# A change to a kernel

A Trainium2 kernel in raw Bass for eight cores. Each change is traced through the code before it is run; then its result is given, and at the end why.

## The inputs

From the reference program:

~~~python
D_MODEL = 1024
BATCH = 1
SEQ = 256
DEPTH = 1
HEAD_DIM = 64
N_HEADS_DIL = 8
N_HEADS_SB = 8
D_DIL = N_HEADS_DIL * HEAD_DIM
D_SB = N_HEADS_SB * HEAD_DIM
D_MIX = D_DIL + D_SB
DIL_PATTERNS = ((128, 1), (512, 4), (2048, 16))
Q_BLOCK = 128
ROPE_THETA = 500000.0
ROPE_DIM = HEAD_DIM // 4
N_MEM = 256
MEM_HEADS = 4
MEM_HEAD_DIM = 128
D_MEM_ATTN = MEM_HEADS * MEM_HEAD_DIM
PEER_HEADS = 8
PEER_NKEYS = 128
PEER_N_EXPERTS = PEER_NKEYS * PEER_NKEYS
PEER_DKEY = 256
PEER_TOPK = 16
PEER_TOKEN_BLOCK = 128
EPS = 1e-6
POS_OFFSET_MAX = 1024
kernel_name = "hybrid_dilated_stickbreaking_peer_block"
_drawn_inputs = setup_inputs
def setup_inputs(seed: int = 0) -> dict:
    key = jax.random.key(seed)
    ks = jax.random.split(key, 24)
    f32 = jnp.float32
    def nrm(k, shape, scale):
        return jax.random.normal(k, shape, f32) * scale
    def gain(k, shape):
        return 1.0 + 0.02 * jax.random.normal(k, shape, f32)
    x = jax.random.normal(ks[0], (BATCH, SEQ, D_MODEL), f32)
    mem = jax.random.normal(ks[1], (BATCH, N_MEM, D_MODEL), f32)
    offset = jax.random.randint(ks[2], (BATCH, 1), 0, POS_OFFSET_MAX, dtype=jnp.int32)
    positions = (offset + jnp.arange(SEQ, dtype=jnp.int32)[None, :]).astype(jnp.int32)
    return {
        "x": x,
        "mem": mem,
        "positions": positions,
        "norm_mix_g": gain(ks[3], (DEPTH, D_MODEL)),
        "w_in": nrm(ks[4], (DEPTH, D_MODEL, 3 * D_MIX), D_MODEL ** -0.5),
        "qnorm_g_dil": gain(ks[5], (DEPTH, HEAD_DIM)),
        "knorm_g_dil": gain(ks[6], (DEPTH, HEAD_DIM)),
        "out_norm_g_dil": gain(ks[7], (DEPTH, D_DIL)),
        "out_norm_g_sb": gain(ks[8], (DEPTH, D_SB)),
        "w_out": nrm(ks[9], (DEPTH, D_MIX, D_MODEL), D_MIX ** -0.5),
        "norm_mem_g": gain(ks[10], (DEPTH, D_MODEL)),
        "norm_memtok_g": gain(ks[11], (DEPTH, D_MODEL)),
        "w_q_mem": nrm(ks[12], (DEPTH, D_MODEL, D_MEM_ATTN), D_MODEL ** -0.5),
        "w_kv_mem": nrm(ks[13], (DEPTH, D_MODEL, 2 * D_MEM_ATTN), D_MODEL ** -0.5),
        "qnorm_g_mem": gain(ks[14], (DEPTH, MEM_HEAD_DIM)),
        "knorm_g_mem": gain(ks[15], (DEPTH, MEM_HEAD_DIM)),
        "w_o_mem": nrm(ks[16], (DEPTH, D_MEM_ATTN, D_MODEL), D_MEM_ATTN ** -0.5),
        "norm_ffn_g": gain(ks[17], (DEPTH, D_MODEL)),
        "w_q_peer": nrm(ks[18], (DEPTH, D_MODEL, PEER_HEADS * PEER_DKEY), D_MODEL ** -0.5),
        "peer_sub_keys": nrm(ks[19], (DEPTH, PEER_HEADS, 2, PEER_NKEYS, PEER_DKEY // 2), (PEER_DKEY // 2) ** -0.5),
        "peer_u": nrm(ks[20], (DEPTH, PEER_N_EXPERTS, D_MODEL), D_MODEL ** -0.5),
        "peer_v": nrm(ks[21], (DEPTH, PEER_N_EXPERTS, D_MODEL), 0.25),
    }
def setup_inputs(seed=0):
    import zlib
    import numpy as np
    out = dict(_drawn_inputs(seed))
    spreads = {}
    factors = {'qnorm_g_dil': 4.009,
     'knorm_g_dil': 4.029,
     'out_norm_g_dil': 4.088,
     'out_norm_g_sb': 4.352,
     'norm_mem_g': 8.0,
     'norm_memtok_g': 8.0,
     'qnorm_g_mem': 8.0,
     'knorm_g_mem': 8.0,
     'norm_ffn_g': 30.22}
    for name, (base, spread) in spreads.items():
        noise = np.random.default_rng([zlib.crc32(name.encode()), seed]).standard_normal(out[name].shape)
        drawn = base * np.exp(spread * noise) if base else spread * noise
        out[name] = __import__('jax').numpy.asarray(drawn.astype(out[name].dtype))
    for name, factor in factors.items():
        out[name] = (out[name] * factor).astype(out[name].dtype)
    return out
~~~

## The kernel

This version passes the check below. Parts that the changes do not touch are left out, as marked.

~~~python
from contextlib import ExitStack
import numpy as np
import concourse.bass as bass
import concourse.mybir as mybir
F32 = mybir.dt.float32
F32R = mybir.dt.float32r
I32 = mybir.dt.int32
U32 = mybir.dt.uint32
ALU = mybir.AluOpType
ACT = mybir.ActivationFunctionType
AX = mybir.AxisListType.X
CORES = 8
P = 128
D = 1024
SEQ = 256
OWN = SEQ // CORES
REP = P // OWN
PARTS = 2 * OWN
NT = SEQ // P
KD = D // P
HD = 64
NH = 8
ROPE = HD // 4
HALF = ROPE // 2
MH, MHD = 4, 128
PH, TOPK = 8, 16
NKEY = 128
EPS = 1e-6
EARLY = [(0, 1, 0, 8), (1, 1, 0, 4), (2, 2, 0, 2), (4, 4, 0, 1)]
LATE = [(0, 1, 8, 8), (1, 1, 4, 4), (2, 2, 2, 3), (4, 4, 1, 2), (8, 8, 0, 1)]
NEARLY = sum(n * m for _, n, _, m in EARLY)
NCAND = NEARLY + sum(n * m for _, n, _, m in LATE)
assert all(any(a <= i < a + n and b <= j < b + m for a, n, b, m in EARLY + LATE)
           for i in range(TOPK) for j in range(TOPK) if (i + 1) * (j + 1) <= TOPK)
def placed(blocks, first):
    sizes = [n * m for _, n, _, m in blocks]
    return [(block, first + sum(sizes[:i])) for i, block in enumerate(blocks)]
EARLY, LATE = placed(EARLY, 0), placed(LATE, NEARLY)
WINDOWS, DILATIONS = (128, 512, 2048), (1, 4, 16)
LOWEST = -3.0e38
MASKED = -1.0e30
TWO_PI_PARTS = (6.28125, 0.0019340515136718750, float(2 * np.pi - 6.28125 - 0.0019340515136718750))
MAGIC = 1.5 * 2.0 ** 23
PI_SAFE = 3.1415925
(Q_B, K_B, K_A, Q_A, V_B, V_A, K_MEM, OUT0, OUT1, V_MEM, Q_MEM, O_MEM, PEER0, PEER1, PEER2, PEER3) = range(16)
ORDER = [(u, a) for u in (K_B, Q_B, K_A, Q_A) for a in range(2)]
ORDER += [(u, a) for u in (V_B, V_A, K_MEM) for a in range(2)]
ORDER += [(u, a) for a in (1, 0) for u in (OUT0, OUT1)]
ORDER += [(V_MEM, 0), (Q_MEM, 0), (Q_MEM, 1), (V_MEM, 1)]
ORDER += [(u, a) for u in (O_MEM, PEER0, PEER1, PEER2, PEER3) for a in range(2)]
PLACE = {half: n for n, half in enumerate(ORDER)}
NW = len(ORDER)
WHALF = 2048
WSLOTS = 6
HI_SLOTS = 5
SPLIT = range(NW - 2)
DVE_LO = [1, 3, 4, 7, 8, 17, 18, 21, 23, 25, 27, 29]
POOL_LO = [n for n in SPLIT if n not in DVE_LO]
COLS = 2 * TOPK
GROUP = 4
SPANS = [(j, j + GROUP) for j in range(0, COLS - GROUP, GROUP)] + [(j, j + 2) for j in range(COLS - GROUP, COLS, 2)]
SPAN_OF = {j: m for m, (first, last) in enumerate(SPANS) for j in range(first, last)}
GATHERS = [("u", j) for j in range(GROUP)]
for j in range(COLS):
    GATHERS += [("u", j + GROUP)] * (j + GROUP < COLS) + [("v", j)]
GATHERS[-14:] = [("u", 27), ("v", 23), ("u", 28), ("v", 24), ("v", 25), ("u", 29), ("v", 26), ("u", 30), ("v", 27),
                 ("v", 28), ("u", 31), ("v", 29), ("v", 30), ("v", 31)]
assert len(set(GATHERS)) == 2 * COLS
PICKED = [0, 1, 2] + list(range(GROUP, COLS + 1, GROUP))
BETWEEN = 1
GATHER_AT = {what: n for n, what in enumerate(GATHERS)}
FIRST_SLOTS = 8
GSLOTS = FIRST_SLOTS + WSLOTS * 2
CONST = {}
_at = 0
for _name, _n in (("same_token", OWN), ("taps", SEQ),
                  ("untapped", SEQ), ("earlier", NT * OWN), ("not_earlier", NT * OWN), ("later", NT * SEQ),
                  ("iota_cand", NCAND)):
    CONST[_name] = slice(_at, _at + _n)
    _at += _n
NCONST = _at
class Signal:
    def __init__(self, sem):
        self.sem, self.n = sem, 0
    def on(self, ins):
        ins.then_inc(self.sem, 1)
        self.n += 1
        return self.n
def hybrid_layer(nc, x, mem, pos, weights, keys, ffn_gain_row, cols, head_gains, consts, u_rows, v_rows, out):
    with ExitStack() as ctx:
        def sb(name, shape, dt=F32):
            return ctx.enter_context(nc.sbuf_tensor(name, shape, dt))
        def sem(name):
            return ctx.enter_context(nc.semaphore(name))
        def room_twice(name, width, parts):
            typed, end = [], 0
            with ExitStack() as room:
                for part, first, n in parts:
                    if first > end:
                        room.enter_context(nc.sbuf_tensor(f"before_{part}", [P, first - end], F32))
                    typed.append(room.enter_context(nc.sbuf_tensor(part, [P, n], F32R)))
                    end = first + n
            return sb(name, [P, width]), typed
        X0 = WSLOTS * WHALF
        room, (*ring_lo, x_hi, x_lo, m_hi, m_lo) = room_twice(
            "room", X0 + 4 * KD * SEQ,
            [(f"ring_lo{s}", s * WHALF, WHALF) for s in range(WSLOTS)]
            + [(name, X0 + i * KD * SEQ, KD * SEQ) for i, name in enumerate(("x_hi", "x_lo", "m_hi", "m_lo"))])
        ring = [room[:, s * WHALF:(s + 1) * WHALF] for s in range(WSLOTS)]
        x_hi, x_lo, m_hi, m_lo = (part[:].rearrange("p (k t) -> p k t", k=KD) for part in (x_hi, x_lo, m_hi, m_lo))
        gathered = [room[:, (X0 + s * D if s < FIRST_SLOTS else (s - FIRST_SLOTS) * D):][:, 0:D] for s in range(GSLOTS)]
        w_hi = [sb(f"w_hi{s}", [P, WHALF], F32R) for s in range(HI_SLOTS)]
        own = sb("own", [P, KD, 2, OWN], F32R)
        own_mem = sb("own_mem", [P, MH, 2, OWN], F32R)
# ... lines 115 to 126 left out
        def constant(name):
            return const[:, CONST[name]]
# ... lines 129 to 133 left out
        later_r = sb("later_r", [P, NT * SEQ], F32R)
        iota_cand = constant("iota_cand")
        eps = sb("eps", [P, 1])
        gain = sb("gain", [P, 2 + 5 * KD + HALF + P])
# ... lines 138 to 155 left out
        PAIR = P + 2 * OWN
        BLOCK = P + OWN
# ... lines 158 to 164 left out
        def places():
            at_ = [0]
            def take(*shape):
                n = int(np.prod(shape))
                at_[0] += n
                assert at_[0] <= stage.shape[1], at_[0]
                part = stage[:, at_[0] - n:at_[0]]
                names = [f"d{i}" for i in range(len(shape))]
                return part.rearrange(f"p ({' '.join(names)}) -> p {' '.join(names)}", **dict(zip(names, shape)))
            return take
        take = places()
# ... lines 176 to 183 left out
        scores = take(2, 2, NKEY)
        top_val, top_id = take(2, 2, TOPK), take(2, 2, TOPK)
        top_pos = take(2, 2, TOPK).bitcast(U32)
        cand_val, cand_id = take(2, NCAND), take(2, NCAND)
        best, best_at = take(2, TOPK), take(2, TOPK)
        best_pos = take(2, TOPK).bitcast(U32)
        qp_pad = take(2, 2, 4, BLOCK)
        expert, gate = take(2, TOPK), take(2, TOPK)
        match = junk[:, 0:TOPK * NCAND].rearrange("p (k c) -> p k c", k=TOPK)
        expert_i = sb("expert_i", [P, 2, TOPK], I32)
        dots = sb("dots", [P, COLS])
        acts = sb("acts", [P, COLS])
        spread = k_memt.rearrange("p c t -> p (c t)").rearrange("p (j t) -> p j t", t=OWN)
        ps = ctx.enter_context(nc.psum_tensor("ps", [P, 8, 512], F32))
        def bank(b, n=1):
            return ps[:, b:b + n, :].rearrange("p b n -> p (b n)")
# ... lines 200 to 243 left out
        cand_grid_ready = sem("cand_grid_ready")
        experts_ready, best_centred, gates_exp = sem("experts_ready"), sem("best_centred"), sem("gates_exp")
        gather_done = [sem(f"gather_done{s}") for s in range(GSLOTS)]
        dots_done, gelu_done, spread_ready, v_used = (
            sem("dots_done"), sem("gelu_done"), sem("spread_ready"), sem("v_used"))
        out_ready, stored = sem("out_ready"), sem("stored")
        dve_step, act_step, pool_step = sem("dve_step"), sem("act_step"), sem("pool_step")
        block = ctx.enter_context(nc.Block())
        def hi_of(n):
            return w_hi[n % HI_SLOTS][:].rearrange("p (k n) -> p k n", k=4)
        def lo_of(n):
            return ring_lo[n % WSLOTS][:].rearrange("p (k n) -> p k n", k=4)
        def raw_of(n):
            return ring[n % WSLOTS].rearrange("p (k n) -> p k n", k=4)
        def w_done(u, a=1):
            return PLACE[u, a] + 1
        def pair_sums(engine, dst, src, pairs, at_):
            a, n, b, m = pairs
            return engine.tensor_tensor(dst[:, at_:at_ + n * m].rearrange("p (a b) -> p a b", a=n),
                                        src[:, 0, a:a + n].unsqueeze(2).broadcast_to([P, n, m]),
                                        src[:, 1, b:b + m].unsqueeze(1).broadcast_to([P, n, m]), ALU.add)
        def group_out(b, par):
            rows = slice(par * HD, (par + 1) * HD)
            return ps[rows, b, 0:8 * OWN].rearrange("p (c q t) -> p c q t", c=4, q=2)[:, :, par, :]
        PART_OF = {Q_B: 0, Q_A: 1, OUT0: 0, OUT1: 1, Q_MEM: 0, PEER0: 0, PEER1: 1, PEER2: 0, PEER3: 1}
        BANK_OF = {Q_B: 4, Q_A: 4, OUT0: 0, OUT1: 3, Q_MEM: 0, PEER0: 6, PEER1: 7, PEER2: 1, PEER3: 2}
        STICK_BANK = {OUT0: 4, OUT1: 5}
        @block.sync
        def _(sp):
            def load_weights(first, last):
                for n in range(first, last):
                    if n >= WSLOTS:
                        sp.wait_ge(w_used, n - WSLOTS + 1)
                    sp.dma_start(ring[n % WSLOTS], weights[n]).then_inc(w_loaded[n % WSLOTS], 16)
# ... lines 278 to 299 left out
        def _(pool):
            step = Signal(pool_step)
            def chain(ins):
                pool.wait_ge(pool_step, step.on(ins))
            pool.memset(eps[:], EPS).then_inc(eps_ready, 1)
            pool.memset(ones[:], 1.0).then_inc(pads_ready, 1)
# ... lines 306 to 320 left out
            for pairs, at_ in EARLY:
                if pairs[1] > 1 and pairs[3] > 1:
                    pair_sums(pool, cand_id[:, 0], top_id[:, 0], pairs, at_).then_inc(cand_grid_ready, 1)
            for n, (table, j) in enumerate(GATHERS):
                if table == "u" and j in PICKED:
                    pool.wait_ge(experts_ready, PICKED.index(j) + 1)
                if n == FIRST_SLOTS:
                    pool.wait_ge(w_used, NW)
# ... lines 329 to 331 left out
                pool.indirect_dma_start(
                    out=gathered[n % GSLOTS], out_offset=None, in_=(u_rows if table == "u" else v_rows),
                    in_offset=bass.IndirectOffsetOnAxis(ap=expert_i[:, j // TOPK, j % TOPK:j % TOPK + 1].bitcast(U32), axis=0),
                ).then_inc(gather_done[n % GSLOTS], 16)
        @block.tensor
        def _(pe):
            def parts_ready(n):
                if n in DVE_LO:
                    pe.wait_ge(dve_lo_ready, DVE_LO.index(n) + 1)
                else:
                    pe.wait_ge(pool_lo_ready, POOL_LO.index(n) + 1)
            def project_rows(u, a, b, parts, tiles=(0, 1)):
                n = PLACE[u, a]
                hi, lo = parts
                parts_ready(n)
                for t in tiles:
                    for k in range(4):
                        for m, (x_, w) in enumerate(((hi, hi_of(n)), (hi, lo_of(n)), (lo, hi_of(n)))):
                            ins = pe.matmul(bank(b + t), x_[:, 4 * a + k, t * P:(t + 1) * P], w[:, k, :],
                                            start=(a == 0 and k == 0 and m == 0), stop=(a == 1 and k == 3 and m == 2))
                if tiles[-1] == NT - 1:
                    ins.then_inc(w_used, 1)
                return ins
            def project_cols(u, a, b):
                n = PLACE[u, a]
                for m, (w, x_) in enumerate(((hi_of(n), x_hi), (hi_of(n), x_lo), (lo_of(n), x_hi))):
# ... lines 358 to 364 left out
                    for c in range(4):
                        for k in range(4):
                            ins = pe.matmul(ps[:, b + c // 2, (c % 2) * SEQ:][:, 0:SEQ],
                                            w[:, k, c * P:(c + 1) * P], x_[:, 4 * a + k, :],
                                            start=(a == 0 and c % 2 == 0 and k == 0 and m == 0),
                                            stop=(a == 1 and k == 3 and m == 2), skip_group_check=True)
                ins.then_inc(w_used, 1)
            def project_own(u, a, b, first, last):
                n = PLACE[u, a]
                parts_ready(n)
                for k in range(4):
                    for m, w in enumerate((hi_of(n), lo_of(n))):
                        ins = pe.matmul(ps[0:PARTS, b, :], own[:, 4 * a + k].rearrange("p w t -> p (w t)"), w[:, k, :],
                                        start=(first and k == 0 and m == 0), stop=(last and k == 3 and m == 1))
                ins.then_inc(w_used, 1)
            def project_own_unit(u):
                for a in range(2):
                    project_own(u, a, BANK_OF[u], a == 0, a == 1)
            def project_own_as_is(u, a):
                n, b = PLACE[u, a], BANK_OF[u]
                pe.wait_ge(w_loaded[n % WSLOTS], 16 * (n // WSLOTS + 1))
                for k in range(4):
                    ins = pe.matmul(ps[0:OWN, b, :], turned[:, 4 * a + k, :], raw_of(n)[:, k, :],
                                    start=(a == 0 and k == 0), stop=(a == 1 and k == 3))
                ins.then_inc(w_used, 1)
            def join_rows(part, b):
                return pe.matmul(bank(b), sum_parts, part, start=True, stop=True)
            def join_turned(part, out_):
                return pe.matmul(out_, part, sum_parts[:, 0:OWN], start=True, stop=True)
            def turn_sums(parts_, b, taken_):
                for k in range(KD):
                    if k % 4 == 0:
                        pe.wait_ge(taken_[k // 4], 1)
                    ins = join_turned(parts_[:, k // 4, (k % 4) * P:][:, 0:P], ps[:, b + k // 4, k % 4 * OWN:][:, 0:OWN])
                    if k % 4 == 3:
                        ins.then_inc(own_turned, 1)
            def sums_of_squares(n, b):
                pe.wait_ge(squares_joined, n)
                pe.matmul(ps[0:PARTS, b, 0:1], square_sums, ones[:], start=True, stop=True).then_inc(o_summed, 1)
            def turn_rows(src, t, b, done):
                for k in range(KD):
                    ins = pe.transpose(ps[:, b + k // 4, (k % 4) * P:][:, 0:P], src[:, t, k * P:(k + 1) * P], ident[:])
                    if k % 4 == 3:
                        ins.then_inc(done, 1)
            def keep_warm(n, b):
                for _ in range(n):
                    pe.matmul(ps[:, b, 0:P], ident[:], ident[:], start=True, stop=True)
# ... lines 412 to 435 left out
            for a in range(NT):
                for c in range(4):
                    ins = pe.matmul(ps[:, 0, a * SEQ + c * 2 * OWN:][:, 0:2 * OWN], k_bt[:, c, a * P:(a + 1) * P],
                                    qb_pad[:, c, :], start=(a == 0 and c == 0), stop=True, skip_group_check=True)
            ins.then_inc(b_scores, 1)
            project_own_unit(Q_A)
# ... lines 442 to 451 left out
            for a in range(NT):
                for s in range(NT):
                    for part in (soft_hi, soft_lo):
                        ins = pe.matmul(ps[:, 0, a * SEQ:(a + 1) * SEQ], later_r[:, s * SEQ + a * P:][:, 0:P],
                                        part[:, s * SEQ:(s + 1) * SEQ], start=False, stop=(s == 1 and part is soft_lo),
                                        skip_group_check=True)
            ins.then_inc(b_summed, 1)
# ... lines 459 to 562 left out
            for n in range(2):
                for a in range(2):
                    i = PLACE[O_MEM, a]
                    for k in range(2):
                        for m, w in enumerate((hi_of(i), lo_of(i))):
                            ins = pe.matmul(ps[0:PARTS, 2 + n, :], own_mem[:, 2 * a + k].rearrange("p w t -> p (w t)"),
                                            w[:, 2 * k + n, :], start=(a == 0 and k == 0 and m == 0),
                                            stop=(a == 1 and k == 1 and m == 1))
                    if n == 1:
# ... lines 572 to 577 left out
            def peer_queries(n):
                pe.wait_ge(taken[PEER0 + n], 1)
                if n >= 2:
                    pe.wait_ge(qp_ready, n - 1)
                for b in range(4):
                    out_ = ps[:, (4, 3)[n % 2], b * OWN:(b + 1) * OWN]
                    if n < 3:
                        ins = join_turned(parts_sb[:, n % 2, b * P:(b + 1) * P], out_)
                    else:
                        ins = pe.transpose(out_, parts_sb[0:OWN, 1, b * P:(b + 1) * P], ident[0:OWN, 0:OWN])
                ins.then_inc(qp_turned, 1)
            def peer_scores(half):
                for g in range(4):
                    pe.wait_ge(qp_ready, 2 * half + g // 2 + 1)
                    for w in range(2):
                        flat = qp_pad[:, half, w].rearrange("p g n -> p (g n)")
                        ins = pe.matmul(ps[:, half, w * NKEY:(w + 1) * NKEY], flat[:, g * P:(g + 1) * P],
                                        key_rows[:, (half * 4 + g) * 2 + w, :], start=(g == 0 and w == 0), stop=(g == 3),
                                        skip_group_check=True)
                ins.then_inc(key_scores, 1)
# ... lines 598 to 624 left out
        def _(act):
            step = Signal(act_step)
            def chain(ins):
                act.wait_ge(act_step, step.on(ins))
            def root(col, n, rows, done, scale=1.0, mean=None):
                mean = mean_of[0:rows, col:col + n] if mean is None else mean
                chain(act.activation(root_of[0:rows, col:col + n], mean, ACT.Ln, bias=eps[0:rows, :], scale=scale))
                act.activation(root_of[0:rows, col:col + n], root_of[0:rows, col:col + n], ACT.Exp,
                               scale=-0.5).then_inc(done, 1)
            def squares(src, col, width, done, scratch):
                rows = src.shape[0]
                chain(act.activation(scratch, src, ACT.Square, scale=float(width) ** -0.5,
                                     accum_out=mean_of[0:rows, col:col + 1]))
                root(col, 1, rows, done)
            def group_squares(b, at_):
                for par in range(2):
                    rows = slice(par * HD, (par + 1) * HD)
                    act.activation(squared[rows, at_:at_ + 4 * PARTS].rearrange("p (c r t) -> p c r t", c=4, r=2),
                                   group_out(b, par).unsqueeze(2).broadcast_to([HD, 4, 2, OWN]), ACT.Square,
                                   scale=(NH * HD) ** -0.5).then_inc(o_squared, 1)
            asked = [0]
            def root_of_sums(col, n, rows, width):
                asked[0] += 1
                act.wait_ge(sums_ready, asked[0])
                root(col, n, rows, roots_ready, 1.0 / width)
            def weights_hi(first, last):
                for n in range(first, last):
                    if n == 1:
                        act.wait_ge(w_hi_ready, 1)
                    act.wait_ge(w_loaded[n % WSLOTS], 16 * (n // WSLOTS + 1))
                    if n >= HI_SLOTS:
                        act.wait_ge(w_used, n - HI_SLOTS + 1)
                    act.activation(hi_of(n), raw_of(n), ACT.Copy).then_inc(w_hi_ready, 1)
            def turned_hi(dst, gains, a, t, b):
                for k in range(4):
                    ins = act.activation(dst[:, 4 * a + k, t * P:(t + 1) * P], ps[:, b, k * P:(k + 1) * P], ACT.Copy,
                                         scale=gains[:, 4 * a + k:4 * a + k + 1])
                return ins
            def mem_hi(t):
                for a in range(2):
                    act.wait_ge(m_turned, 2 * t + a + 1)
                    turned_hi(m_hi, mem_gain, a, t, 6 + a).then_inc(m_hi_ready, 1)
            def x_part_hi(a, t):
                act.wait_ge(x_turned, 2 * t + a + 1)
                turned_hi(x_hi, x_gain, a, t, 2 * t + a).then_inc(x_hi_ready, 1)
            def own_hi(first, last):
                act.activation(own[:, first:last, 0, :], turned[:, first:last], ACT.Copy).then_inc(own_hi_ready, 1)
            def take_part(u, scale=1.0):
                act.wait_ge(w_used, w_done(u))
                act.activation(parts_sb[:, PART_OF[u], :], ps[0:PARTS, BANK_OF[u], :], ACT.Copy, scale=scale).then_inc(taken[u], 1)
            def take_rows(u, dst, b):
                act.wait_ge(w_used, w_done(u))
                act.activation(dst.rearrange("p t n -> p (t n)"), bank(b, 2), ACT.Copy).then_inc(taken[u], 1)
# ... lines 678 to 703 left out
            for par in range(2):
                rows = slice(par * HD, (par + 1) * HD)
                act.activation(qb_pad[rows, :, par * OWN:(par + 1) * OWN],
                               ps[rows, 5, 0:4 * OWN].rearrange("p (c t) -> p c t", c=4), ACT.Copy,
# ... lines 708 to 737 left out
            for par in range(2):
                rows = slice(par * HD, (par + 1) * HD)
                act.activation(qa_pad[rows, :, :, par * OWN:(par + 1) * OWN],
                               ps[rows, 1, 0:4 * OWN].rearrange("p (g c t) -> p g c t", g=2, c=2),
# ... lines 742 to 773 left out
            act.activation(squared[:, 0:KD * PARTS].rearrange("p (k r t) -> p k r t", k=KD, r=2),
                           mixed.unsqueeze(2).broadcast_to([P, KD, 2, OWN]), ACT.Square,
                           scale=D ** -0.5).then_inc(h_squared, 1)
            root_of_sums(44, NT * MH, P, MHD)
# ... lines 778 to 792 left out
            act.activation(mprobs[:], ps[:, 4, 0:SEQ], ACT.Exp, bias=peak[:, 4:5], scale=root_of[:, 16:17],
                           accum_out=peak[:, 5:6]).then_inc(m_exp, 1)
            act.wait_ge(w_used, w_done(V_MEM))
            act.activation(v_mem[:, 1, :], bank(7), ACT.Copy).then_inc(taken[V_MEM], 1)
# ... lines 797 to 805 left out
            def take_queries(n):
                act.wait_ge(qp_turned, n + 1)
                act.wait_ge(pads_ready, 5)
                half = n // 2
                for w in range(2):
                    ins = act.activation(
                        qp_pad[:, half, w, 2 * (n % 2):2 * (n % 2) + 2, 0:OWN],
                        ps[:, (4, 3)[n % 2], 0:4 * OWN].rearrange(
                            "p (g w t) -> p g w t", g=2, w=2)[:, :, w, :], ACT.Copy)
                ins.then_inc(qp_ready, 1)
# ... lines 816 to 821 left out
            for late, blocks in enumerate((EARLY, LATE)):
                act.wait_ge(ids_ready, late + 1)
                for (a, n, b, m), at_ in blocks:
                    if not late and n > 1 and m > 1:
                        continue
                    sums = cand_id[:, 0, at_:at_ + n * m].rearrange("p (a b) -> p a b", a=n)
                    for i in range(min(n, m)):
                        if n <= m:
# ... lines 830 to 842 left out
            def gates(half):
                act.wait_ge(best_centred, half + 1)
                act.wait_ge(h_scaled, 2)
                act.activation(gate[:, half, :], gate[:, half, :], ACT.Exp, scale=root_of[:, 15:16],
                               accum_out=peak[:, 6 + half:7 + half]).then_inc(gates_exp, 1)
            def gelu(m):
                first, last = SPANS[m]
                act.wait_ge(dots_done, last)
                act.activation(acts[:, first:last], dots[:, first:last], ACT.Gelu).then_inc(gelu_done, 1)
            gates(0)
            for m in range(BETWEEN):
# ... lines 854 to 858 left out
        def _(dve):
            step = Signal(dve_step)
            def chain(ins):
                dve.wait_ge(dve_step, step.on(ins))
            def settle():
                dve.wait_ge(dve_step, step.n)
            def shifted_means(col, n, rows, scale=1.0):
                step.on(dve.tensor_scalar(shifted[0:rows, col:col + n], mean_of[0:rows, col:col + n], scale, EPS,
                                          ALU.mult, ALU.add))
            def newton(col, n, rows, done=None):
                a, y, t = (part[0:rows, col:col + n] for part in (shifted, root_of, newton_tmp))
                settle()
                chain(dve.scalar_tensor_tensor(t, a, -0.5, y, ALU.mult, ALU.mult))
                chain(dve.tensor_tensor(t, t, y, ALU.mult))
                ins = dve.scalar_tensor_tensor(y, t, 1.5, y, ALU.add, ALU.mult)
                if done is not None:
                    ins.then_inc(done, 1)
                else:
                    chain(ins)
            asked = [0]
            def inverse_root(col, n, rows, width):
                asked[0] += 1
                dve.wait_ge(sums_ready, asked[0])
                shifted_means(col, n, rows, 1.0 / width)
                dve.wait_ge(roots_ready, asked[0])
                newton(col, n, rows)
            def weights_lo(n):
                dve.wait_ge(w_hi_ready, SPLIT.index(n) + 1)
                dve.tensor_tensor(lo_of(n), raw_of(n), hi_of(n).bitcast(F32), ALU.subtract).then_inc(dve_lo_ready, 1)
            def turned_lo(hi, lo, gains, a, t, b):
                for k in range(4 * a, 4 * a + 4):
                    at_ = (slice(None), k, slice(t * P, (t + 1) * P))
                    ins = dve.scalar_tensor_tensor(lo[at_], ps[:, b, k % 4 * P:(k % 4 + 1) * P], gains[:, k:k + 1],
                                                   hi[at_].bitcast(F32), ALU.mult, ALU.subtract)
                return ins
            def mem_lo(t):
                for a in range(2):
                    dve.wait_ge(m_hi_ready, 2 * t + a + 1)
                    turned_lo(m_hi, m_lo, mem_gain, a, t, 6 + a).then_inc(m_lo_ready, 1)
            def x_part_lo(a, t):
                dve.wait_ge(x_hi_ready, NT * a + t + 1)
                turned_lo(x_hi, x_lo, x_gain, a, t, 2 * t + a).then_inc(x_lo_ready, 1)
            def own_lo(n, first, last):
                dve.wait_ge(own_hi_ready, n)
                dve.tensor_tensor(own[:, first:last, 1, :], turned[:, first:last], own[:, first:last, 0, :].bitcast(F32),
                                  ALU.subtract).then_inc(own_ready, 1)
            def group_gained(b, first):
                for par in range(2):
                    rows = slice(par * HD, (par + 1) * HD)
                    dve.tensor_tensor(turned[rows, first:first + 4], group_out(b, par),
                                      mixed_gain[rows, first:first + 4].unsqueeze(2).broadcast_to([HD, 4, OWN]),
                                      ALU.mult).then_inc(o_gained, 1)
            def group_scale(n, col, b):
                dve.wait_ge(o_rooted, n)
                step.on(dve.tensor_scalar(shifted[0:PARTS, col:col + 1], ps[0:PARTS, b, 0:1], EPS, None, ALU.add))
                newton(col, 1, PARTS, o_scaled)
            def join_squares(first, blocks):
                src = squared[:, first:first + blocks * PARTS]
                dve.tensor_reduce(square_sums, src.rearrange("p (c q) -> p q c", c=blocks), AX,
                                  ALU.add).then_inc(squares_joined, 1)
            for t in range(NT):
                dve.wait_ge(x_rooted, t + 1)
# ... lines 921 to 934 left out
            for t in range(NT):
                step.on(dve.tensor_scalar(angle[:, 0, t * HALF:(t + 1) * HALF], freq, posf[:, t:t + 1], None, ALU.mult))
            settle()
            full, turns, rest = (angle[:, i, :] for i in range(3))
            for c in range(2):
                chain(dve.tensor_scalar(turns, full, float(1 / (2 * np.pi)), 0.25 * (1 - c), ALU.mult, ALU.add))
                chain(dve.tensor_scalar(turns, turns, MAGIC, None, ALU.add))
                chain(dve.tensor_scalar(turns, turns, MAGIC, None, ALU.subtract))
                chain(dve.scalar_tensor_tensor(rest, turns, -TWO_PI_PARTS[0], full, ALU.mult, ALU.add))
                chain(dve.scalar_tensor_tensor(rest, turns, -TWO_PI_PARTS[1], rest, ALU.mult, ALU.add))
                chain(dve.scalar_tensor_tensor(rest, turns, -TWO_PI_PARTS[2], rest, ALU.mult, ALU.add))
                chain(dve.tensor_scalar(rest, rest, float(np.pi / 2) * (1 - c), PI_SAFE, ALU.add, ALU.min))
                ins = dve.tensor_scalar(cossin[:, c].rearrange("p t f -> p (t f)"), rest, -PI_SAFE, None, ALU.max)
                if c:
                    ins.then_inc(angles, 1)
# ... lines 950 to 962 left out
            def norm_and_turn(rows, np_, tiles, w, col, ready):
# ... lines 964 to 967 left out
                chain(dve.tensor_tensor(sq, flat, flat, ALU.mult))
                dve.tensor_reduce(mean_of[0:np_, col:col + n], sq.rearrange("p (g d) -> p g d", d=HD), AX,
                                  ALU.add).then_inc(sums_ready, 1)
                inverse_root(col, n, np_, HD)
                chain(dve.tensor_tensor(heads, heads, root_of[0:np_, col:col + n].unsqueeze(2).broadcast_to([np_, n, HD]),
                                        ALU.mult))
                chain(dve.tensor_tensor(heads, heads, hgain[0:np_, w, :].unsqueeze(1).broadcast_to([np_, n, HD]), ALU.mult))
                four = [rope_tmp[0:np_, i, 0:n * HALF].rearrange("p (t h f) -> p t h f", h=NH, f=HALF) for i in range(4)]
                by_tile = rows.rearrange("p t (h d) -> p t h d", d=HD)
                for t in range(tiles):
                    x1, x2 = by_tile[:, t, :, 0:HALF], by_tile[:, t, :, HALF:ROPE]
                    cos, sin = (cossin[0:np_, c, t, :].unsqueeze(1).broadcast_to([np_, NH, HALF]) for c in range(2))
                    for i, (a, b) in enumerate(((x1, cos), (x2, sin), (x2, cos), (x1, sin))):
                        step.on(dve.tensor_tensor(four[i][:, t], a, b, ALU.mult))
                settle()
                x1, x2 = by_tile[:, :, :, 0:HALF], by_tile[:, :, :, HALF:ROPE]
                for t in range(tiles):
                    step.on(dve.tensor_tensor(x1[:, t], four[0][:, t], four[1][:, t], ALU.subtract))
                    ins = dve.tensor_tensor(x2[:, t], four[2][:, t], four[3][:, t], ALU.add)
                    if t < tiles - 1:
                        step.on(ins)
                settle()
                ins.then_inc(ready, 1)
            dve.wait_ge(loaded_const, 16)
            dve.wait_ge(b_log, 1)
            by_head = soft.rearrange("p (a h t) -> p a h t", a=NT, h=NH)
            chain(dve.scalar_tensor_tensor(soft, bank(0), 0.0, soft, ALU.max, ALU.add))
            dve.tensor_tensor(by_head, by_head, earlier.unsqueeze(2).broadcast_to([P, NT, NH, OWN]),
                              ALU.mult).then_inc(b_soft, 1)
            dve.wait_ge(b_soft_hi, 1)
# ... lines 998 to 1002 left out
            dve.tensor_tensor(stick.rearrange("p (a h t) -> p a h t", a=NT, h=NH),
                              bank(0).rearrange("p (a h t) -> p a h t", a=NT, h=NH),
                              not_earlier.unsqueeze(2).broadcast_to([P, NT, NH, OWN]), ALU.add).then_inc(b_masked, 1)
            dve.wait_ge(qa_taken, 1)
            norm_and_turn(q_a.unsqueeze(1), OWN, 1, 0, 36, qa_normed)
            mem_lo(1)
            dve.wait_ge(a_scores, 1)
            for g in range(2):
                chain(dve.tensor_tensor(probs[:, g, :], ps[:, 1, g * SEQ:(g + 1) * SEQ], untapped, ALU.add))
                chain(dve.tensor_reduce(peak[:, g:g + 1], probs[:, g, :], AX, ALU.max))
                dve.tensor_scalar(peak[:, g:g + 1], peak[:, g:g + 1], -HD ** -0.5, None, ALU.mult).then_inc(a_max, 1)
            for g in range(2):
                dve.wait_ge(a_exp, g + 1)
                total = peak[:, 2 + g:3 + g]
                chain(dve.scalar_tensor_tensor(probs[:, g, :], probs[:, g, :], 1.0, taps, ALU.mult, ALU.mult,
                                               accum_out=total))
                chain(dve.reciprocal(total, total))
                dve.tensor_scalar(probs[:, g, :], probs[:, g, :], total, None, ALU.mult).then_inc(a_probs, 1)
# ... lines 1021 to 1035 left out
            for n, u in enumerate((OUT0, OUT1)):
                dve.wait_ge(behind_taken, n + 1)
                dve.wait_ge(w_used, PLACE[u, 0] + 1)
                dve.scalar_tensor_tensor(out_parts[:, n, :], ps[0:PARTS, BANK_OF[u], :], root_of[0:PARTS, 13:14], out_parts[:, n, :],
                                         ALU.mult, ALU.add).then_inc(taken[u], 1)
            dve.wait_ge(taken[K_MEM], 1)
            flat = k_mem.rearrange("p t n -> p (t n)")
            heads = k_mem.rearrange("p t (h d) -> p (t h) d", d=MHD)
            chain(dve.tensor_tensor(junk[:], flat, flat, ALU.mult))
            dve.tensor_reduce(mean_of[:, 44:44 + NT * MH], junk[:].rearrange("p (g d) -> p g d", d=MHD), AX,
                              ALU.add).then_inc(sums_ready, 1)
            def add_to_h():
                for n in range(2):
                    dve.wait_ge(out_joined, n + 1)
                    at_ = slice(n * 512, (n + 1) * 512)
                    dve.tensor_tensor(h[:, at_], h[:, at_], ps[:, 4 + n, :], ALU.add).then_inc(h_ready, 1)
            def gained(n, b, gains):
                for a in range(2):
                    four = slice(4 * a, 4 * a + 4)
                    dve.wait_ge(own_turned, 2 * (n - 1) + a + 1)
                    chain(dve.tensor_tensor(mixed[:, four], ps[:, b + a, 0:4 * OWN].rearrange("p (k t) -> p k t", k=4),
                                            h_turned[:, four], ALU.add))
                    dve.tensor_tensor(turned[:, four], mixed[:, four], gains[:, four].unsqueeze(2).broadcast_to([P, 4, OWN]),
                                      ALU.mult).then_inc(turned_ready, 1)
                    if n == 2:
# ... lines 1061 to 1067 left out
            inverse_root(44, NT * MH, P, MHD)
            dve.tensor_tensor(heads, heads, root_of[:, 44:44 + NT * MH].unsqueeze(2).broadcast_to([P, NT * MH, MHD]),
                              ALU.mult).then_inc(mk_normed, 1)
            dve.wait_ge(h_rooted, 1)
            step.on(dve.tensor_scalar(shifted[0:PARTS, 14:15], ps[0:PARTS, 3, 0:1], EPS, None, ALU.add))
            newton(14, 1, PARTS, h_scaled)
            weights_lo(21)
# ... lines 1075 to 1082 left out
            dve.wait_ge(mq_rooted, 1)
            step.on(dve.tensor_scalar(shifted[:, 16:17], ps[:, 3, 0:1], EPS, None, ALU.add))
            newton(16, 1, P)
            dve.wait_ge(m_scores, 1)
            chain(dve.tensor_reduce(peak[:, 4:5], ps[:, 4, 0:SEQ], AX, ALU.max))
            dve.scalar_tensor_tensor(peak[:, 4:5], peak[:, 4:5], -1.0, root_of[:, 16:17], ALU.mult,
                                     ALU.mult).then_inc(m_max, 1)
# ... lines 1090 to 1092 left out
            dve.wait_ge(m_probs_turned, 1)
            dve.tensor_copy(mprobs_t[:].rearrange("p s t -> p (s t)"), ps[:, 5, 0:SEQ]).then_inc(m_probs_t, 1)
            dve.wait_ge(m_out_hi, 1)
            dve.tensor_tensor(own_mem[:, :, 1, :], ps[:, 1, 0:MH * OWN].rearrange("p (c t) -> p c t", c=MH),
                              own_mem[:, :, 0, :].bitcast(F32), ALU.subtract).then_inc(m_out_ready, 1)
            weights_lo(25)
            dve.wait_ge(m_added, 1)
            dve.tensor_tensor(out_parts[:, 0, :], ps[0:PARTS, 2, :], out_parts[:, 0, :], ALU.add).then_inc(taken[O_MEM], 1)
            dve.wait_ge(w_used, w_done(O_MEM))
            dve.tensor_tensor(out_parts[:, 1, :], ps[0:PARTS, 3, :], out_parts[:, 1, :], ALU.add).then_inc(mem_added, 1)
            gained(2, 0, ffn_gain)
            weights_lo(27)
            weights_lo(29)
            def first_eight(rows, values, places):
                for row, val in zip(rows, values):
                    step.on(dve.max(val[:, 0:8], row))
                settle()
                for row, val, place in zip(rows, values, places):
                    step.on(dve.max_index(place[:, 0:8], val[:, 0:8], row))
                settle()
            def next_eight(rows, rest, values, places):
                for row, left, val in zip(rows, rest, values):
                    step.on(dve.match_replace(left, val[:, 0:8], row, LOWEST))
                settle()
                for row, val in zip(rest, values):
                    step.on(dve.max(val[:, 8:16], row))
                settle()
                for row, val, place in zip(rest, values, places):
                    step.on(dve.max_index(place[:, 8:16], val[:, 8:16], row))
                settle()
            def candidates(dst, src, blocks):
                for pairs, at_ in blocks:
                    step.on(pair_sums(dve, dst, src, pairs, at_))
            def number(half, eight):
                at_ = slice(8 * eight, 8 * eight + 8)
                chain(dve.tensor_copy(top_id[:, half, :, at_], top_pos[:, half, :, at_]))
                ins = dve.tensor_scalar(top_id[:, half, 0, at_], top_id[:, half, 0, at_], float(NKEY), None, ALU.mult)
                if half == 0:
                    ins.then_inc(ids_ready, 1)
                else:
                    chain(ins)
                    candidates(cand_id[:, half], top_id[:, half], (EARLY, LATE)[eight])
            def take_experts(half, eight):
                at_, n = slice(8 * eight, 8 * eight + 8), (NEARLY, NCAND)[eight]
                chain(dve.tensor_copy(best_at[:, half, at_], best_pos[:, half, at_]))
                for first, last in zip(PICKED, PICKED[1:]):
                    if first == 0 or (half, eight) != (first // TOPK, first % TOPK // 8):
                        continue
                    group = slice(first % TOPK, first % TOPK + last - first)
                    for k in range(group.start, group.stop):
                        step.on(dve.scalar_tensor_tensor(match[:, k, 0:n], iota_cand[:, 0:n], best_at[:, half, k:k + 1],
                                                         cand_id[:, half, 0:n], ALU.is_equal, ALU.mult,
                                                         accum_out=expert[:, half, k:k + 1]))
                    settle()
                    dve.tensor_copy(expert_i[:, half, group], expert[:, half, group]).then_inc(experts_ready, 1)
            def choose(half):
                dve.wait_ge(key_scores, half + 1)
                two = range(2)
                raw = [ps[:, half, w * NKEY:(w + 1) * NKEY] for w in two]
                rest = [scores[:, half, w, :] for w in two]
                lists = [top_val[:, half, w, :] for w in two], [top_pos[:, half, w, :] for w in two]
                sums, places = cand_val[:, half], [best_pos[:, half]]
                first_eight(raw, *lists)
                number(half, 0)
                if half == 0:
                    dve.wait_ge(ids_ready, 1)
                    chain(dve.tensor_tensor(expert[:, 0, 0:1], top_id[:, 0, 0, 0:1], top_id[:, 0, 1, 0:1], ALU.add))
                    dve.tensor_copy(expert_i[:, 0, 0:1], expert[:, 0, 0:1]).then_inc(experts_ready, 1)
                candidates(sums, top_val[:, half], EARLY)
                settle()
                first_eight([sums[:, 0:NEARLY]], [best[:, half]], places)
                if half == 0:
                    dve.wait_ge(cand_id_ready, 3)
                    dve.wait_ge(cand_grid_ready, 1)
                take_experts(half, 0)
                next_eight(raw, rest, *lists)
                number(half, 1)
                candidates(sums, top_val[:, half], LATE)
                settle()
                next_eight([sums], [sums], [best[:, half]], places)
                if half == 0:
                    dve.wait_ge(cand_id_ready, 10)
                take_experts(half, 1)
                dve.tensor_scalar(gate[:, half], best[:, half], best[:, half, 0:1], None,
                                  ALU.subtract).then_inc(best_centred, 1)
            def finish_gates(half):
                dve.wait_ge(gates_exp, half + 1)
                chain(dve.reciprocal(peak[:, 6 + half:7 + half], peak[:, 6 + half:7 + half]))
                chain(dve.tensor_scalar(gate[:, half], gate[:, half], peak[:, 6 + half:7 + half], None, ALU.mult))
            def dot_group(m):
                for j in range(*SPANS[m]):
                    n = GATHER_AT["u", j]
                    dve.wait_ge(gather_done[n % GSLOTS], 16 * (n // GSLOTS + 1))
                    dve.scalar_tensor_tensor(gathered[n % GSLOTS], gathered[n % GSLOTS], 1.0, x_rep, ALU.mult, ALU.mult,
                                             accum_out=dots[:, j:j + 1]).then_inc(dots_done, 1)
            def weigh_group(m):
                at_ = slice(*SPANS[m])
                n = at_.stop - at_.start
                dve.wait_ge(gelu_done, m + 1)
                chain(dve.tensor_tensor(acts[:, at_], acts[:, at_],
                                        gate.rearrange("p h k -> p (h k)")[:, at_], ALU.mult))
                dve.tensor_tensor(spread[:, at_, :], same_token.unsqueeze(1).broadcast_to([P, n, OWN]),
                                  acts[:, at_].unsqueeze(2).broadcast_to([P, n, OWN]),
                                  ALU.mult).then_inc(spread_ready, 1)
            choose(0)
# ... lines 1198 to 1211 left out
            for m in range(BETWEEN, len(SPANS)):
                dot_group(m)
                weigh_group(m)
            for n, (summed, count) in enumerate(((half_summed, 1), (v_used, COLS))):
                dve.wait_ge(summed, count)
                at_ = slice(n * 512, (n + 1) * 512)
                dve.tensor_tensor(out_rows[:, at_], h[0:OWN, at_], ps[0:OWN, 5 + n, :], ALU.add).then_inc(out_ready, 1)
def core_constants(core):
    c = np.zeros((P, NCONST), np.float32)
# ... lines 1221 to 1223 left out
    back = token[p % OWN][:, None] - token[None, :]
    taps = sum(((back >= 0) & (back <= w) & (back % d == 0)).astype(np.float32) for w, d in zip(WINDOWS, DILATIONS))
    c[:, CONST["taps"]] = taps
    c[:, CONST["untapped"]] = np.where(taps == 0, MASKED, 0)
    key = token.reshape(NT, P).T[:, :, None]
    before = (key < token[:OWN]).reshape(P, NT * OWN)
    c[:, CONST["earlier"]] = before
    c[:, CONST["not_earlier"]] = np.where(before, 0, MASKED)
    c[:, CONST["later"]] = -(key >= token).astype(np.float32).reshape(P, NT * SEQ)
    c[:, CONST["iota_cand"]] = np.arange(NCAND)
    return c
def kernel(x, mem, positions, norm_mix_g, w_in, qnorm_g_dil, knorm_g_dil, out_norm_g_dil, out_norm_g_sb, w_out,
# ... lines 1236 to 1239 left out
    def blocks(w, n):
        k, c = w.shape[0] // P, w.shape[1] // n
        return w.reshape(k, P, n, c).transpose(2, 1, 0, 3)
    w_in, w_kv = np.asarray(w_in)[0], np.asarray(w_kv_mem)[0]
    units = dict(zip((Q_A, K_A, V_A, Q_B, K_B, V_B), blocks(w_in, 6)))
    units.update(zip((K_MEM, V_MEM), blocks(w_kv, 2)))
    units.update(zip((OUT0, OUT1), blocks(np.asarray(w_out)[0], 2)))
    units[Q_MEM] = blocks(np.asarray(w_q_mem)[0], 1)[0]
    units[O_MEM] = blocks(np.asarray(w_o_mem)[0], 1)[0]
    units.update(zip((PEER0, PEER1, PEER2, PEER3), blocks(np.asarray(w_q_peer)[0], 4)))
    weights = np.stack([np.split(units[u], 2, axis=1)[a].reshape(P, WHALF) for u, a in ORDER])
    keys = np.ascontiguousarray(np.asarray(peer_sub_keys)[0].reshape(2 * PH, NKEY, P).transpose(2, 0, 1)).reshape(P, WHALF)
    mixed_g = np.concatenate([np.asarray(out_norm_g_dil)[0], np.asarray(out_norm_g_sb)[0]])
    freq = np.float32(500000.0) ** (-np.arange(0, ROPE, 2, dtype=np.float32) / np.float32(ROPE))
    cols = np.concatenate([np.asarray(qnorm_g_mem).T, np.asarray(knorm_g_mem).T,
                           np.asarray(norm_mem_g)[0].reshape(KD, P).T, np.asarray(norm_ffn_g)[0].reshape(KD, P).T,
                           mixed_g.reshape(KD, P).T, np.asarray(norm_mix_g)[0].reshape(KD, P).T,
                           np.asarray(norm_memtok_g)[0].reshape(KD, P).T,
                           np.broadcast_to(freq, (P, HALF)),
                           (np.arange(P)[:, None] % OWN == np.arange(P) % OWN).astype(np.float32)], axis=1)
    head_gains = np.concatenate([np.asarray(qnorm_g_dil), np.asarray(knorm_g_dil)], axis=0)
# ... lines 1261 to 1269 left out
    ap = {n: nc.dram_tensor(n, a.shape, mybir.dt.from_np(a.dtype), kind="ExternalInput").ap()
          for n, a in in_maps[0].items()}
    out = nc.dram_tensor("out", (OWN, D), F32, kind="ExternalOutput").ap()
    hybrid_layer(nc, out=out, **ap)
    r = run_bass_kernel_spmd(nc, in_maps, core_ids=list(range(CORES)))
    return np.concatenate([r.results[c]["out"] for c in range(CORES)], axis=0).reshape(1, SEQ, D)
~~~

## The check

Each version is built for the chip and then run in the instruction-level simulator with its race detector on. The run must end, and the outputs must be finite and agree with the reference within bounds. A version can fail by a data race, a semaphore race, a deadlock, NaN or inf, wrong values, a read of memory that it has not written, or a refusal by the build. The simulator fills memory that was never written with NaN and refuses most reads of bytes that still belong to an earlier tile. The race detector takes semaphore waits and drains, with what follows from them, as order. Queue order serves between TensorE's matmuls and transposes, except in the row-tile case below; on another engine it does not order a compute instruction's write after an earlier compute instruction's read, whatever the distance. It also counts as data races, when nothing orders them, two engines on one PSUM bank and 32-partition quadrant, reads included; two matmuls from different row tiles of one tiling mode into one bank and quadrant; and two Pool instructions in which different Q7 cores both read or both write the same 16 partitions, the cores being counted from each operand's start partition. A wait on an engine's compute instruction covers its earlier compute instructions. Most reads of SBUF or PSUM bytes last written under another tensor's name are refused, padding included.

## Change 1, to the kernel above

~~~diff
--- before.py
+++ after.py
@@ -66,7 +66,7 @@
 GATHERS[-14:] = [("u", 27), ("v", 23), ("u", 28), ("v", 24), ("v", 25), ("u", 29), ("v", 26), ("u", 30), ("v", 27),
                  ("v", 28), ("u", 31), ("v", 29), ("v", 30), ("v", 31)]
 assert len(set(GATHERS)) == 2 * COLS
-PICKED = [0, 1, 2] + list(range(GROUP, COLS + 1, GROUP))
+PICKED = [0, 1] + list(range(TOPK // 2, COLS + 1, TOPK // 2))
 BETWEEN = 1
 GATHER_AT = {what: n for n, what in enumerate(GATHERS)}
 FIRST_SLOTS = 8
@@ -1135,16 +1135,13 @@
             def take_experts(half, eight):
                 at_, n = slice(8 * eight, 8 * eight + 8), (NEARLY, NCAND)[eight]
                 chain(dve.tensor_copy(best_at[:, half, at_], best_pos[:, half, at_]))
-                for first, last in zip(PICKED, PICKED[1:]):
-                    if first == 0 or (half, eight) != (first // TOPK, first % TOPK // 8):
-                        continue
-                    group = slice(first % TOPK, first % TOPK + last - first)
-                    for k in range(group.start, group.stop):
-                        step.on(dve.scalar_tensor_tensor(match[:, k, 0:n], iota_cand[:, 0:n], best_at[:, half, k:k + 1],
-                                                         cand_id[:, half, 0:n], ALU.is_equal, ALU.mult,
-                                                         accum_out=expert[:, half, k:k + 1]))
-                    settle()
-                    dve.tensor_copy(expert_i[:, half, group], expert[:, half, group]).then_inc(experts_ready, 1)
+                hit = match[:, 0:8, 0:n]
+                chain(dve.tensor_tensor(hit, iota_cand[:, 0:n].unsqueeze(1).broadcast_to([P, 8, n]),
+                                        best_at[:, half, at_].unsqueeze(2).broadcast_to([P, 8, n]), ALU.is_equal))
+                chain(dve.tensor_tensor(hit, hit, cand_id[:, half, 0:n].unsqueeze(1).broadcast_to([P, 8, n]), ALU.mult))
+                chain(dve.tensor_reduce(expert[:, half, at_], hit, AX, ALU.add))
+                rest = slice(8 * eight + (half == 0 and eight == 0), 8 * eight + 8)
+                dve.tensor_copy(expert_i[:, half, rest], expert[:, half, rest]).then_inc(experts_ready, 1)
             def choose(half):
                 dve.wait_ge(key_scores, half + 1)
                 two = range(2)
~~~

### Trace

1. The diff, hunk by hunk.
   - `PICKED` goes from `[0, 1, 2, 4, 8, ..., 32]` to `[0, 1, 8, 16, 24, 32]`. It sets the count and values of Pool's waits on `experts_ready`.
   - In `take_experts`, the per-k `scalar_tensor_tensor` loop with `accum_out`, its `settle()` and the per-group copies go. In their place come an `is_equal` into `hit = match[:, 0:8, 0:n]`, an in-place multiply by `cand_id`, a `tensor_reduce` into `expert[:, half, at_]`, and one copy into `expert_i[:, half, rest]` that raises `experts_ready`. `match` is part of `junk`.

2. Sizes. EARLY gives 8 + 4 + 4 + 4 = 20 = `NEARLY`. LATE gives 8 + 4 + 6 + 8 + 8 = 34, so `NCAND` is 54. `match` is 16 × 54 = 864 columns of `junk`, and `hit` is [P, 8, 20] or [P, 8, 54] with a row step of 54. It stays inside the old view, and no storage is added.

3. Does every operand of the three instructions fit? `iota_cand[:, 0:n].unsqueeze(1)` and `cand_id[:, half, 0:n].unsqueeze(1)` broadcast to [P, 8, n]. `best_at[:, half, at_].unsqueeze(2)` is [P, 8, 1], broadcast to [P, 8, n]. Each pattern is the partition axis plus two free dims, with steps of 0, 1 or 54. All operands are fp32 in SBUF and start at partition 0, so no quadrant mismatch arises on VectorE. The reduce runs along the free axis, [P, 8, n] to [P, 8], matching `expert[:, half, at_]`. The operands are legal.

4. Values. `best_at` holds positions 0 to 53 converted to fp32, and `iota_cand` holds `np.arange(NCAND)`. `is_equal` therefore gives exactly one 1.0 per row. The product keeps one id below 16384, and a sum of that id and zeros is exact in fp32. The copy converts it to int32 as before. For half 0, eight 0, only the first 20 candidates are compared, and the positions come from `sums[:, 0:NEARLY]`, so the match always lies within n = 20. The values agree with the old form.

5. Could an unwritten `cand_id` put NaN into the product? For half 0 the call follows `dve.wait_ge(cand_id_ready, 3)` and `dve.wait_ge(cand_grid_ready, 1)`. In EARLY, ACT writes the three blocks with n or m equal to 1, and Pool writes the 2 × 2 block, which gives counts of 3 and 1. The second call follows `cand_id_ready, 10`. The body of ACT's loop is partly left out; its waits and columns are unchanged, and the old code read the same 0:n. For half 1, `number` calls `candidates(cand_id[:, half], ...)` through `step.on`, and the later `settle()` in `choose` covers it. Every element read is written and ordered.

6. Order inside the new block. The copy into `best_at` is chained, so its read by `is_equal` waits. The first `tensor_tensor` is chained before the multiply reads `hit`. The multiply works in place with identical patterns and is chained before the reduce. The reduce is chained before the copy to `expert_i`. The Trainium skill's VectorE page says the DRAIN does not make a same-engine read-after-write safe, so these waits are needed, and all are present.

7. Reuse of `hit` across four calls. Call (0,0) writes rows of 20, call (0,1) rows of 54, and so on. The previous reader is the `tensor_reduce`, which is chained, so the next `is_equal` cannot overtake it. No element is reduced before this call has written it. Earlier use of `junk` in the memory key norm is also DVE work, many waits back. Old row 0 of `match` was first written in half 1 and is now written in half 0. `junk` users in left-out lines are not visible, but rows 1 to 7 right beside it were already written at that point.

8. Does the reduce clash with the early expert? In `choose(0)`, a chained add writes `expert[:, 0, 0:1]`, then `dve.tensor_copy(expert_i[:, 0, 0:1], expert[:, 0, 0:1])` reads it and raises only `experts_ready`. The old loop began at k = 1; the new reduce overwrites column 0, a write after a read on VectorE that queue order does not settle. After that copy, however, come `candidates(sums, top_val[:, half], EARLY)` through `step.on` and then `settle()`, and `first_eight` settles twice more. Those waits are on later DVE instructions, which cover the earlier copy. The hazard closes at the `settle()` after `candidates`.

9. Does the copy overwrite an offset that Pool is reading? Pool may be gathering with `expert_i[:, 0, 0:1]` after `experts_ready` 1. `rest` is `slice(0 + 1, 8)` for half 0, eight 0, so only columns 1 to 7 are written. The other calls write columns 8:16 of half 0, then 0:8 and 8:16 of half 1, all before Pool waits for them. The bytes are disjoint.

10. Counting `experts_ready`. Increment 1 is the early expert, 2 is call (0,0), 3 is (0,1), 4 is (1,0) and 5 is (1,1). Pool waits at u0 for 1, u1 for 2, u8 for 3, u16 for 4 and u24 for 5; index 32 never occurs as a j. For u2, u7 or u15 no wait is needed, since the group's copy was already waited for. The last 14 entries of `GATHERS` still list u in rising order, and every v follows its u: v23 follows u23, v27 follows u30. No gather reads a column ahead of its count, and increments come from one queue in order.

11. Can the coarser groups lock up? u1 to u3 now need call (0,0), which runs before anything on DVE waits for a gather. `dot_group(0)` needs u0 to u3 at positions 0 to 3, ahead of u8 and its wait for count 3. With `n == FIRST_SLOTS`, Pool waits for `w_used`, which rests on weights, not experts. The printed body of `choose(1)` waits on `key_scores` but on no gather. The slot waits (lines 329 to 331) and the DVE calls in 1198 to 1211 are left out, and the hunk does not change them. No printed line waits for `experts_ready` except Pool's, whose largest value is 5, equal to the increments. The printed chain is acyclic.

12. Removed waits. The old `settle()` covered the `accum_out` instructions; the chain on the reduce replaces it. The final copy is still read only by Pool, through `experts_ready`. The group copies that vanish took their increments with them, and the shorter `PICKED` matches.

13. No fault follows from the printed lines. The riskiest new access is the reduce over `expert[:, 0, 0:1]` after the early copy's read, closed by `settle()` following `candidates(sums, top_val[:, half], EARLY)`. The next is the copy beside Pool's live offset, closed by `rest` starting at 1. The remaining doubt is an unseen wait on the old count of ten. The forecast is a pass.

Verdict before the run: it passes the check (chance of passing: 90 in 100).

### Result

The version passed the check. It also gave the right result on a Trainium2 chip.

## Why change 1 passed

A near version failed with a data race:

~~~text
RaceCondition: Single-core race (core 0)
WRITE(expert_i) without proper synchronization with prior op READ(expert_i) that updates gather_done0 to 16, but this WRITE only waited on gather_done0 >= 0.
Prior Instruction I-185 :  PL DMACopy out=[dt.float32@room_set+12288:[[20480, 128], [1, 1024]]] in=[dt.float32@u_rows_set:[[1024, 16384], [1, 1024]], dt.uint32@expert_i_set:[[32, 128], [1, 1]], R[Pool_last_index_183]] queue=qPoolDynamic mode=Copy oob_is_err=True cce_op=AluOpType.bypass single_packet=False ant_dge_precooked=False  update:S[gather_done0]+=16
[cut]
~~~

From that version to this one:

~~~diff
--- before.py
+++ after.py
@@ -1141,5 +1141,6 @@
                 chain(dve.tensor_tensor(hit, hit, cand_id[:, half, 0:n].unsqueeze(1).broadcast_to([P, 8, n]), ALU.mult))
                 chain(dve.tensor_reduce(expert[:, half, at_], hit, AX, ALU.add))
-                dve.tensor_copy(expert_i[:, half, at_], expert[:, half, at_]).then_inc(experts_ready, 1)
+                rest = slice(8 * eight + (half == 0 and eight == 0), 8 * eight + 8)
+                dve.tensor_copy(expert_i[:, half, rest], expert[:, half, rest]).then_inc(experts_ready, 1)
             def choose(half):
                 dve.wait_ge(key_scores, half + 1)
~~~

The easiest place to break is column 0 of `expert_i`. In `choose(0)` the line `dve.tensor_copy(expert_i[:, 0, 0:1], expert[:, 0, 0:1])` raises `experts_ready` to 1. Pool then issues the u0 gather, whose DMA reads its offsets from that column. Only `gather_done0` reaching 16 marks that read as over, and `take_experts` waits for no gather.

The near version copied `expert_i[:, half, at_]`, which is columns 0 to 7 in the first call. The message names the pair: a WRITE to `expert_i` against the READ by I-185 (offset `[1, 1]` of `expert_i`, table `u_rows`, updating `gather_done0`), with the write having waited only for `gather_done0 >= 0`. Writing the same value again is still a race.

Here `rest = slice(8 * eight + (half == 0 and eight == 0), 8 * eight + 8)` makes the first copy columns 1 to 7. Pool gathers from those only after `experts_ready` 2. The other three calls write eight columns each, and Pool gathers from those only after `experts_ready` 3, 4 and 5. No column is written once a gather may read it. The old loop had the same protection in `if first == 0 ...: continue`.

The reduce still rewrites `expert[:, 0, 0:1]`, but that tensor is read on VectorE alone, and `settle()` after `candidates(sums, top_val[:, half], EARLY)` covers the earlier copy. The rule, disjoint columns or a wait on the gather, comes from the message and the code.

The trace in hindsight. The forecast was right. Step 9 decided it: `rest` starts at 1 while Pool may be reading column 0, exactly the pair in the near version's message. Step 8 closed the neighbouring hazard on `expert` column 0. Recounted: 20 and 54 candidates, 864 columns of `match`, five increments of `experts_ready` against waits of 1 to 5. Steps 5, 7 and 11 touched left-out lines (the ACT loop body, other users of `junk`, the slot waits); the pass settles for the checker the doubt about an unseen wait on an old count of `experts_ready`.

To carry over. When per-group index copies are merged into one wider copy, check that it leaves out any column already released to an indirect DMA, unless a wait or a drain orders it after that gather's completion.
